# A change to a kernel

A Trainium2 kernel in raw Bass. Each change is traced through the code before it is run; then its result is given, and at the end why.

## The inputs

From the reference program:

~~~python
D_MODEL = 1024
BATCH = 1
SEQ = 256
DEPTH = 2
HEAD_DIM = 64
ROPE_DIM = HEAD_DIM // 4
ROPE_THETA = 500000.0
NORM_EPS = 1e-6
Q_BLOCK = 128
SCALE = HEAD_DIM ** -0.5
NEG = -1e30
FORCE = 1e9
NSA_HEADS = 5
CMP_BLOCK = 32
CMP_STRIDE = 16
CMP_HIDDEN = 128
SLC_BLOCK = 64
SLC_TOPN = 16
WIN = 512
DSA_HEADS = 5
IDX_HEADS = 8
IDX_DIM = 32
IDX_ROPE_DIM = IDX_DIM // 4
DSA_TOPK_MAX = 256
DIL_PAIRS = ((128, 1), (512, 4), (2048, 16))
DIL_HEADS_PER_GROUP = 2
DIL_HEADS = len(DIL_PAIRS) * DIL_HEADS_PER_GROUP
DIL_KEYS = DIL_PAIRS[0][0] // DIL_PAIRS[0][1] + 1
D_MIX = (NSA_HEADS + DSA_HEADS + DIL_HEADS) * HEAD_DIM
D_FF = 2816
CONV_WIDTH = 3
IN_SPLITS = (
    NSA_HEADS * HEAD_DIM,
    HEAD_DIM, HEAD_DIM,
    HEAD_DIM, HEAD_DIM,
    HEAD_DIM, HEAD_DIM,
    3 * NSA_HEADS,
    DSA_HEADS * HEAD_DIM, HEAD_DIM, HEAD_DIM,
    IDX_HEADS * IDX_DIM, IDX_DIM, IDX_HEADS,
    DIL_HEADS * HEAD_DIM, DIL_HEADS * HEAD_DIM, DIL_HEADS * HEAD_DIM,
)
DEPTH_2 = 1
def setup_inputs(seed=0):
    out = dict(first_inputs(seed))
    for name, value in second_inputs(seed + 1).items():
        if name != "x":
            out[name + "_2"] = value
    return out
def setup_inputs(seed=0):
    import zlib
    import numpy as np
    out = dict(_drawn_inputs(seed))
    spreads = {}
    factors = {'cmp_pos': 4.847,
     'conv_b': 3.905,
     'lru_b_a_2': 64.0,
     'lru_b_x_2': 52.181,
     'hgrn_norm_2': 3.982,
     'lru_conv_b_2': 4.097}
    for name, (base, spread) in spreads.items():
        noise = np.random.default_rng([zlib.crc32(name.encode()), seed]).standard_normal(out[name].shape)
        drawn = base * np.exp(spread * noise) if base else spread * noise
        out[name] = jnp.asarray(drawn.astype(out[name].dtype))
    for name, factor in factors.items():
        out[name] = (out[name] * factor).astype(out[name].dtype)
    return out
~~~

## The kernel

This version passes the check below. Parts that the changes do not touch are left out, as marked.

~~~python
from contextlib import ExitStack
from itertools import zip_longest
import numpy as np
import concourse.bass as bass
from concourse import mybir
F32 = mybir.dt.float32
F32R = mybir.dt.float32r
BF16 = mybir.dt.bfloat16
ALU = mybir.AluOpType
ACT = mybir.ActivationFunctionType
AX = mybir.AxisListType
D = 1024
L = 256
# ... lines 14 to 16 left out
CH = 2048
RAW = 4
SPL = 3
AHEAD = SPL - 1
PIECE = 256
FIRST = (128, 184)
# ... lines 23 to 31 left out
    at, n = {}, 0
    for name, w in (("lp", 8), ("lcw", 8), ("lcb", 2), ("psc", 2),
                    ("scw", 6), ("hn", 256), ("wa", 256), ("wx", 256), ("pw", 256), ("rcnt", 512), ("reset", 256)):
        at[name] = (n, w)
# ... lines 36 to 38 left out
    at, n = {"ident": (0, 128), "n10": (128, 8)}, FIRST[0] + 8
    for name, w in (("cosh", 16), ("sinh", 16), ("cosi", 8), ("sini", 8)):
        at[name] = (n, w)
# ... lines 42 to 50 left out
        at[name] = (n, w)
# ... lines 52 to 89 left out
        self.owner, self.sem, self.n, self.at = owner, sem, 0, {}
    def __call__(self, *key):
        self.n += 1
        self.at[key] = self.n
        self.owner.prev = (self.sem, self.n)
# ... lines 95 to 104 left out
        self.e, self.counting, self.seen, self.prev = e, counting, {}, None
    def wait_ge(self, sem, value):
        if self.seen.get(sem.name, 0) < value:
            self.e.wait_ge(sem, value)
            self.seen[sem.name] = value
# ... lines 110 to 114 left out
def program(nc, wst, prm, msk, prm2, gains, lvl, xt, x, out):
    ctx = ExitStack()
    with ctx:
# ... lines 118 to 122 left out
        tile_at = {entry[1:5]: m for m, entry in enumerate(plan)}
        NT = len(plan)
        at, NPRM = param_layout()
        at2, NPRM2 = second_layout()
        raw = sb("raw", [128, RAW, CH])
# ... lines 128 to 133 stand in the diff
        gh = sb("gh", [128, 2, 2, L], F32R)
        gl = sb("gl", [128, 2, 2, L], F32R)
# ... lines 136 to 141 stand in the diff
        gb = sb("gb", [128, D])
        rl = sb("rl", [128, 2, 512])
        E = sb("E", [128, 4, 512])
# ... lines 145 to 149 left out
        cc = sb("cc", [128, 2, L])
        th = sb("th", [128, 2, L])
        lv = sb("lv", [128, 8, 128], mybir.dt.uint16)
        PB = [ctx.enter_context(nc.psum_tensor(f"pb{i}", [128, 512], F32)) for i in range(8)]
# ... lines 154 to 181 left out
        norm_of = {n: nscr[i % 2] for i, n in enumerate(
            [("n1", 0), ("n2", 0), ("n1", 1), ("n2", 1), "final", ("mp", 2), "post1", ("lp", 2), "post2"])}
# ... lines 184 to 220 left out
        pr, cv = M[:, 6:8, :], lf
        ua, uu = (E[:, i, :].rearrange("p (f q) -> p f q", f=2) for i in range(2))
        spread_r = rl[:, 1, 0:L]
# ... lines 224 to 229 stand in the diff
            return (mg[:, 0, :, :], mg[:, 1, :, :]) if b else (gh[:, 0, :, :], gl[:, 0, :, :])
        def mixed_at(b):
            if b < 2:
                return gh[:, b, :, :], gl[:, b, :, :]
# ... lines 234 to 244 left out
            return t + (2 if n else 2 * half)
        MERGEB = ((4, 5), (0, 1))
        TQ, SQ, VQ, GQ, DQ = (Queue() for _ in range(5))
# ... lines 248 to 265 stand in the diff
        s_x, s_ident = sem("s_x"), sem("s_ident")
        s_prm, s_msk, s_out, s_prm2, s_lvl, s_gb = (sem(n) for n in ("s_prm", "s_msk", "s_out", "s_prm2", "s_lvl", "s_gb"))
        s_first, s_half = sem("s_first"), [sem("s_half0"), sem("s_half1")]
# ... lines 269 to 271 left out
        nth = {m: n for n, m in enumerate(order)}
        def landed(m):
            return s_raw[m % RAW], 16 * (m // RAW + 1)
# ... lines 275 to 288 left out
        def lo_of(m):
            return lo_g if on_pool(m) else lo_v
        def lows(m):
            return (lo_g[m], lo_v[m]) if low_shared(m) else (lo_of(m)[m],)
        def is_last(m):
# ... lines 294 to 308 stand in the diff
            return order[n] if n < len(order) else None
        def tiles_before(m):
            return m + AHEAD + RAW
        R, SW, KB, KD, CT = 0, 9, 11, 12, 18
        IQ, IK, KCV, U = 15, 17, 18, 6
        def full(slot, c, scale=1.0):
# ... lines 315 to 374 left out
        DOWNB = {(t, n): 4 + 2 * t + n for t in range(2) for n in range(2)}
        LAST_DOWN = (10, 10, 15)
        TURNB = {"n1": ((2, 3), (4, 5)), "n2": ((2, 3), (6, 7)), "mp": ((2, 3), (0, 1)), "lp": ((2, 3), (4, 5))}
# ... lines 378 to 383 stand in the diff
            if name == "n2":
                return x_new[("out", l), t, h]
            if name == "lp":
                return x_new["post1", t, h]
            return x_new[("down", l - 1), t, h] if l else (s_x, 16)
# ... lines 389 to 394 stand in the diff
            x1, x2 = view[:, :, :, 0:r2], view[:, :, :, r2:2 * r2]
            tb = [w[:, 0:n].rearrange("p (t h r) -> p t h r", t=2, r=r2) for w in room]
            def tab(name):
# ... lines 398 to 405 left out
        def tensor_program(e):
            q = TQ
            free = [None] * 8
            def bank_free(b):
                if free[b] is not None:
                    q.wait_ge(*free[b])
            def weights_ready(m):
                q.wait_ge(*hi[m])
                for low in lows(m):
                    q.wait_ge(*low)
# ... lines 416 to 545 left out
            def wide_by_k(m, banks, ready, high):
                behind = 2
                wh, wl = (w.rearrange("p (k c) -> p k c", k=8) for w in parts(m))
                blocks = [(slice(j * 128, j * 128 + 128), PB[banks[j]]) for j in range(2)]
                weights_ready(m)
                for i in range(8 + behind):
                    if i < 8:
                        q.wait_ge(*high[i])
                        for s, b in blocks:
                            e.matmul(b[:, 0:L], wl[:, i, s], hh[:, i, :], start=False, stop=False)
                    k = i - behind
                    if k >= 0:
                        q.wait_ge(*ready[k])
                        for j, (s, b) in enumerate(blocks):
                            mm = e.matmul(b[:, :], wh[:, k, s], hb2[:, k, :, :].rearrange("p i q -> p (i q)"), start=False,
                                          stop=k == 7)
                            if k == 7:
                                mm.then_inc(*(used(m) if j else half_used(m)))
            def wide(m, banks, ready):
                wh, wl = (w.rearrange("p (k c) -> p k c", k=8) for w in parts(m))
                blocks = [(slice(j * 128, j * 128 + 128), PB[banks[j]]) for j in range(2)]
                q.wait_ge(*hi[m])
                for (s, b), bank in zip(blocks, banks):
                    bank_free(bank)
                    for k in range(7):
                        q.wait_ge(*ready[k])
                        e.matmul(b[:, :], wh[:, k, s], hb2[:, k, :, :].rearrange("p i q -> p (i q)"), start=k == 0, stop=False)
                q.wait_ge(*ready[7])
                q.wait_ge(*lo_of(m)[m])
                for s, b in blocks:
                    for k in range(8):
                        e.matmul(b[:, 0:L], wl[:, k, s], hh[:, k, :], start=False, stop=False)
# ... lines 578 to 583 stand in the diff
                q.wait_ge(*gl_done[m])
                if j == 0:
                    for b in range(4, 8):
                        bank_free(b)
                for t in range(2):
                    s = slice(128 * t, 128 * t + 128)
                    for k in range(2):
                        ah, al = gh[:, j % 2, k, s], gl[:, j % 2, k, s]
                        for n in range(2):
                            o = PB[DOWNB[t, n]][:, :]
                            c = slice(512 * n, 512 * n + 512)
                            e.matmul(o, ah, wh[:, k, c], start=j == 0 and k == 0, stop=False)
                            e.matmul(o, ah, wl[:, k, c], start=False, stop=False)
                            mm = e.matmul(o, al, wh[:, k, c], start=False, stop=last and k == 1)
                    mm.then_inc(*(used(m) if t else half_used(m)))
            def down_quarter(l, t, n):
                j = LAST_DOWN[l]
                m = tile_at[l, "down", j, 0]
                wh, wl = (w.rearrange("p (k c) -> p k c", k=2) for w in parts(m))
                weights_ready(m)
                q.wait_ge(*gl_done[m])
                s, c, o = slice(128 * t, 128 * t + 128), slice(512 * n, 512 * n + 512), PB[DOWNB[t, n]][:, :]
                for k in range(2):
                    e.matmul(o, gh[:, j % 2, k, s], wh[:, k, c], start=False, stop=False)
                    e.matmul(o, gh[:, j % 2, k, s], wl[:, k, c], start=False, stop=False)
                    mm = e.matmul(o, gl[:, j % 2, k, s], wh[:, k, c], start=False, stop=k == 1)
                mm.then_inc(*(used(m) if t and n else half_used(m, t, n)))
                if l < 2:
                    free[DOWNB[t, n]] = x_new[("down", l), t, n]
# ... lines 613 to 698 left out
                a0, u0 = tile_at[l, "up", 0, 0], tile_at[l, "up", 11, 0]
# ... lines 700 to 711 left out
                        wide(tile_at[l, "up", j, 0], (0, 1), n2)
                        wide(tile_at[l, "up", 11 + j, 0], (2, 3), n2)
                        down(tile_at[l, "down", j - 1, 0], j - 1, False)
# ... lines 715 to 940 left out
            def second_block():
# ... lines 942 to 1101 left out
                for (t, n), b in DOWNB.items():
                    free[b] = b_used["post1", t, n]
                lp = [hl_done[("lp", 2), k] for k in range(8)]
                turn_half(("lp", 2), 0, 0)
                turn_half(("lp", 2), 1, 0)
# ... lines 1107 to 1124 stand in the diff
        def scalar_program(e):
            q = SQ
            def split(m):
                if m is None:
                    return
                w = plan[m][5]
                q.wait_ge(*landed(m))
                if slot_before(m) is not None:
                    q.wait_ge(*used[slot_before(m)])
                if is_last(m):
                    e.activation(stacked(m)[:, :, 0, :], raw[:, m % RAW, 0:w].rearrange("p (k c) -> p k c", k=8),
                                 ACT.Copy).then_inc(*hi(m))
                elif in_halves(m):
                    for c, done in ((0, hi("half", m)), (CH // 2, hi(m))):
# ... lines 1139 to 1145 stand in the diff
                q.wait_ge(*stream_ready(n, t, h))
                e.activation(squared(n, t, h), X[:, t, 512 * h:512 * h + 512], ACT.Square, scale=1.0 / 32,
                             accum_out=norm_of[n][:, 2 * t + h:2 * t + h + 1]).then_inc(*squares(n, t, h))
            def square_half(n, h):
                for t in range(2):
                    square(n, t, h)
            def high_half(n, h, gain):
                q.wait_ge(s_prm, 16)
                for b in (2 * h, 2 * h + 1):
                    q.wait_ge(*turned[n, b])
                    for i in range(2):
                        k = 2 * b + i
                        a = e.activation(hh[:, k, :], PB[TURNB[n[0]][h][b % 2]][:, i * L:i * L + L], ACT.Copy,
                                         scale=gain[:, k:k + 1])
                        if n[0] == "lp":
                            a.then_inc(*hh_done(n, "column", k))
                    if n[0] != "lp":
                        a.then_inc(*hh_done(n, b))
            def diagonal(n):
                q.wait_ge(s_ident, 16)
                for t in range(2):
                    q.wait_ge(*powed[n, t])
                    e.activation(PT[:, 0, 128 * t:128 * t + 128], ident, ACT.Copy,
                                 scale=norm_of[n][:, 6 + t:7 + t]).then_inc(*diag(n, t))
            def layer(l):
                def project(b, t, bank):
# ... lines 1172 to 1174 left out
                    e.activation(P[:, t, c0:c0 + w], PB[bank][:, 0:w], ACT.Copy,
                                 scale=norm_of["n1", l][:, 6 + t:7 + t]).then_inc(*proj0(l, b, t))
                def transposed(n):
                    b = PAIRB[n]
                    q.wait_ge(*mm_qk[l, n])
                    for i, (c, w, scale, copies) in enumerate(turn_pairs[n]):
                        for slot, r0, r1, rows in copies:
                            a = e.activation(QT[r1:r1 + rows, slot, :], PB[b][r0:r0 + rows, i * L:i * L + L], ACT.Copy,
                                             scale=scale)
# ... lines 1184 to 1266 left out
                        q.wait_ge(*(used if i else half_used)[tile_at[l, "up", j, 0]])
# ... lines 1268 to 1272 left out
                        q.wait_ge(*gl_done[tile_at[l, "down", j - 1, 0]])
# ... lines 1274 to 1281 left out
                        q.wait_ge(*(used if i else half_used)[tile_at[l, "up", 11 + j, 0]])
# ... lines 1283 to 1289 left out
                        q.wait_ge(*used[tile_at[l, "down", j - 2, 0]])
                    e.activation(gh[:, j % 2, :, :], th[:, :, :], ACT.Copy).then_inc(*gh_done(tile_at[l, "down", j, 0]))
# ... lines 1292 to 1398 left out
            def post_square(n, t, c, done):
                q.wait_ge(*done(t, c))
                e.activation(E[:, 2 * t + c, :], PB[DOWNB[t, c]][:, :], ACT.Square, scale=1.0 / 32,
                             accum_out=norm_of[n][:, 2 * t + c:2 * t + c + 1]).then_inc(*squares(n, t, c))
# ... lines 1403 to 1406 left out
            def second_block():
# ... lines 1408 to 1545 left out
                for n, k in enumerate(BRANCHES):
                    for half in range(2):
                        for qq in gates_of(n == 0, half):
# ... lines 1549 to 1555 left out
                            if n == 0 and qq == 0:
                                q.wait_ge(*mm_small["pool"])
                                q.wait_ge(*dve["pool diff"])
                                for f in range(2):
                                    a = e.activation(s4[:, f, :], PB[6][:, 256 * f:256 * f + 256], ACT.Copy,
                                                     scale=psc[:, f:f + 1])
# ... lines 1562 to 1566 left out
                            for t in range(2) if qq % 2 else ():
# ... lines 1568 to 1570 left out
                                e.activation(GT[:, n % 2, t, 512 * (qq // 2):512 * (qq // 2) + 512],
                                             PB[gate_bank(n, qq // 2, t)][:, :], ACT.Tanh,
                                             scale=0.5).then_inc(*gated(n, qq // 2, t))
# ... lines 1574 to 1587 left out
                ahead(2, "out", 1, 1)
                post_square("post1", 0, 1, summed_by)
                post_square("post1", 1, 1, summed_by)
# ... lines 1591 to 1612 stand in the diff
            layer(1)
            second_block()
        def vector_program(e):
            q = VQ
            def split(m):
                if m is None or on_pool(m):
                    return
                w = plan[m][5]
                q.wait_ge(*hi[m])
# ... lines 1622 to 1629 stand in the diff
                z = norm_of[n]
                e.scalar_tensor_tensor(z[:, 4 + t:5 + t], z[:, 2 * t:2 * t + 1], 1e-6, z[:, 2 * t + 1:2 * t + 2], ALU.add,
                                       ALU.add).then_inc(*mean_sq(n, t))
            def means(n):
                for t in range(2):
                    for h in range(2):
                        q.wait_ge(*squares[n, t, h])
                    mean(n, t)
            def low_part(n, b, gain):
                q.wait_ge(*(hh_done[n, "column", 2 * b + 1] if n[0] == "lp" else hh_done[n, b]))
                for i in range(2):
                    k = 2 * b + i
                    e.scalar_tensor_tensor(hl[:, k, :], PB[TURNB[n[0]][b // 2][b % 2]][:, i * L:i * L + L], gain[:, k:k + 1],
                                           hh[:, k, :].bitcast(F32), ALU.mult, ALU.subtract).then_inc(*hl_done(n, k))
# ... lines 1644 to 1646 left out
            def summed(l, j, i, dst):
                if l < 2:
                    q.wait_ge(*ff_low[l, j, i])
                    e.tensor_tensor(dst, PB[i][:, 0:L], dst, ALU.add).then_inc(*ff_sum(l, j, i))
                    return
                q.wait_ge(*(used if i else half_used)[tile_at[l, "up", j, 0]])
                e.tensor_reduce(dst, PB[2 * (j % 2) + i][:, :].rearrange("p (h q) -> p q h", h=2), AX.X,
                                ALU.add).then_inc(*ff_sum(l, j, i))
# ... lines 1655 to 1956 left out
                        e.tensor_copy(spread_r, PB[4][:, 0:L]).then_inc(*dve(l, "spread"))
# ... lines 1958 to 1981 left out
                    m = tile_at[l, "down", j, 0]
# ... lines 1983 to 2066 left out
            def post_gain(n, t, c, gain_at):
                q.wait_ge(*squares[n, t, c])
                q.wait_ge(s_gb, gain_at)
                cs = slice(512 * c, 512 * c + 512)
                e.tensor_tensor(XN[:, t, cs], PB[DOWNB[t, c]][:, :], gb[:, cs], ALU.mult).then_inc(*b_used(n, t, c))
            def post_add(n, t):
                z = norm_of[n]
                q.wait_ge(*powed[n, t])
                q.wait_ge(*b_used[n, t, 1])
                for c in range(2):
                    cs = slice(512 * c, 512 * c + 512)
                    e.scalar_tensor_tensor(X[:, t, cs], XN[:, t, cs], z[:, 6 + t:7 + t], X[:, t, cs], ALU.mult,
                                           ALU.add).then_inc(*x_new(n, t, c))
# ... lines 2080 to 2082 left out
            def second_block():
# ... lines 2084 to 2119 left out
                e.tensor_copy(spread_r, PB[6][:, 0:L]).then_inc(*dve(2, "spread"))
# ... lines 2121 to 2334 left out
                for n, k in enumerate(BRANCHES):
                    for half in range(2):
# ... lines 2337 to 2354 left out
                        for t in range(2):
# ... lines 2356 to 2364 left out
                            if n:
                                q.wait_ge(*q.prev)
                                e.tensor_tensor(ms, ms, gt, ALU.add).then_inc(*b_used(n, half, t, "sum"))
# ... lines 2368 to 2375 left out
                for t in range(2):
                    q.wait_ge(*squares["post1", t, 1])
                    mean("post1", t)
                    post_gain("post1", t, 1, 32)
                    post_add("post1", t)
                n = ("lp", 2)
                low_half(n, 0, par2("lp"))
# ... lines 2383 to 2417 stand in the diff
            e.memset(kcm, 0.0).then_inc(*dve("kcm"))
            layer(0)
            layer(1)
            second_block()
        def pool_program(e):
            q = GQ
            def split(m):
# ... lines 2425 to 2427 left out
                q.wait_ge(*(hi["half", m] if in_halves(m) else hi[m]))
                if slot_before(m) is not None:
                    q.wait_ge(*used[slot_before(m)])
                for c in range(0, w, PIECE):
                    s = slice(c, c + PIECE)
                    if c == CH // 2 and in_halves(m):
                        q.wait_ge(*hi[m])
                    if is_last(m):
                        k = slice(c // 64, (c + PIECE) // 64)
                        g = e.tensor_tensor(stacked(m)[:, k, 1, :], raw[:, m % RAW, s].rearrange("p (k c) -> p k c", c=64),
                                            stacked(m)[:, k, 0, :].bitcast(F32), ALU.subtract)
                        continue
# ... lines 2440 to 2449 stand in the diff
                n1 = min(nth[tile_at[tile]] + AHEAD, len(order) - 1)
                for n in range(n0, n1 + 1):
                    split(order[n])
                return n1 + 1
            m = 0
            for l in range(2):
# ... lines 2456 to 2467 left out
                e.memset(ones, 1.0).then_inc(*ones_set(l))
                root(("n2", l))
                m = ahead_to(m, l, "down", 10, 0)
            q.wait_ge(*ff_glu[1, 6])
            for zz in (Z[0], rl[:, 0, :]):
                g = e.memset(zz, 0.0)
            g.then_inc(*zero_g("scan"))
            z, zf = norm_of["mp", 2], norm_of["final"]
            for t in range(2):
                q.wait_ge(*mean_sq["both", t])
                e.tensor_tensor(z[:, 6 + t:7 + t], zf[:, 4 + t:5 + t], half[:, 0:1], ALU.pow).then_inc(*powed(("mp", 2), t))
            m = ahead_to(m, 2, "tok", 0, 0)
            for t in range(2):
                q.wait_ge(*mean_sq[("mp", 2), t])
                e.tensor_tensor(zf[:, 6 + t:7 + t], z[:, 4 + t:5 + t], half[:, 0:1], ALU.pow).then_inc(*powed("final", t))
            m = ahead_to(m, 2, "tok", 0, 1)
            m = ahead_to(m, 2, "gate", BRANCHES[2], 1)
            q.wait_ge(*mean_sq["scan"])
            e.tensor_tensor(r8, ss8, half, ALU.pow).then_inc(*powed("scan"))
# ... lines 2487 to 2495 stand in the diff
                e.dma_start(XN[:, h, :].rearrange("p (i c) -> p i c", i=2),
                            xt[2 * h:2 * h + 2].rearrange("i p c -> p i c")).then_inc(s_xt[h], 16)
            def load_halves(m):
# ... lines 2499 to 2502 left out
            def load(m):
                w = plan[m][5]
                if m >= RAW:
                    if is_raw(m - RAW):
                        q.wait_ge(*mm_cmp[m - RAW])
                    else:
                        q.wait_ge(*hi[m - RAW])
                        for low in lows(m - RAW):
                            q.wait_ge(*low)
                e.dma_start(raw[:, m % RAW, 0:w], wst[m, :, 0:w]).then_inc(s_raw[m % RAW], 16)
# ... lines 2513 to 2522 left out
            second = tile_at[1, "up", 2, 0]
            outer = tiles_before(tile_at[2, "out", 0, 0])
            ffn = tiles_before(tile_at[2, "up", 0, 0])
            for m in range(RAW, NT):
                if m == RAW:
                    e.dma_start(mskt[:, :, :], msk).then_inc(s_msk, 16)
                if m == tile_at[0, "up", 0, 0]:
                    e.dma_start(gb[:, :], gains[0]).then_inc(s_gb, 16)
                if m == second:
                    q.wait_ge(*x_new[("out", 1), 1, 1])
                    e.dma_start(PQ[:, 0:NPRM2], prm2).then_inc(s_prm2, 16)
                    e.dma_start(lv[:, :, :], lvl).then_inc(s_lvl, 16)
                if m == outer:
                    q.wait_ge(*b_used["merged", 3])
                    e.dma_start(gb[:, :], gains[1]).then_inc(s_gb, 16)
                if m == ffn:
# ... lines 2539 to 2545 stand in the diff
                    e.dma_start(out[0, 128 * t:128 * t + 128, c], X[:, t, c]).then_inc(s_out, 16)
            q.wait_ge(s_out, 64)
        programs = ((TQ, tensor_program, nc.tensor), (SQ, scalar_program, nc.scalar), (VQ, vector_program, nc.vector),
# ... lines 2549 to 2555 left out
def second_weights(inputs, name, j, k):
# ... lines 2557 to 2565 left out
        return w["w_branch"][j].reshape(2, 128, 2, 512).transpose(2, 0, 1, 3).reshape(4, 128, 512)
    if name == "branch":
        return w["w_branch"][j][:, 512 * k:512 * k + 512].reshape(2, 128, 512)
    if name == "out":
# ... lines 2570 to 2576 stand in the diff
    aq, akc, avc, aks, avs, akw, avw, ag, bq, bk, bv, biq, bik, biw, cq, ck, cv = (
        list(range(o[i], o[i + 1])) for i in range(17))
    cols = [biq, bik, biw, ag, 1, akc, avc, bk, 8, aq, aks, akw, bq, cq, ck, avs, avw, bv, cv]
# ... lines 2580 to 2613 left out
def lay_params(inputs):
    at, n = param_layout()
# ... lines 2616 to 2657 left out
    at, n = second_layout()
# ... lines 2659 to 2704 left out
~~~

## The check

Each version is built for the chip and then run in the instruction-level simulator with its race detector on. The run must end, and the outputs must be finite and agree with the reference within bounds. A version can fail by a data race, a semaphore race, a deadlock, NaN or inf, wrong values, a read of memory that it has not written, or a refusal by the build. The simulator fills memory that was never written with NaN and refuses most reads of bytes that still belong to an earlier tile.

## Change 1, to the kernel above

~~~diff
--- before.py
+++ after.py
@@ -128,6 +128,7 @@
         whi = sb("whi", [128, SPL, CH], F32R)
         wlo = sb("wlo", [128, SPL, CH], F32R)
         X = sb("X", [128, 2, D])
+        xn_at = nc.sbuf_base
         XN = sb("XN", [128, 2, D])
         hb2 = sb("hb2", [128, 8, 2, L], F32R)
         hh, hl = hb2[:, :, 0, :], hb2[:, :, 1, :]
@@ -136,6 +137,7 @@
         mg = sb("mg", [128, 2, 2, L], F32R)
         prmt = sb("prmt", [128, NPRM])
         mskt = sb("mskt", [128, 9, 128], BF16)
+        pq_at = nc.sbuf_base
         PQ = sb("PQ", [128, 2 * PCOLS + ROOM])
         P = PQ[:, 0:2 * PCOLS].rearrange("p (t c) -> p t c", t=2)
         QT = PQ[:, 2 * PCOLS:2 * PCOLS + 21 * L].rearrange("p (j q) -> p j q", q=L)
@@ -224,6 +226,25 @@
         scaled = XN[:, :, :].rearrange("p t (k q) -> p (t k) q", q=L)
         gain_sq = XN[:, 0, :]
         ones = PT[:, 1, 0:128]
+        def again(name, at, cols, dt):
+            return nc.alloc_sbuf_tensor_at(name, [128, cols], dt, offset=at)[:, :]
+        fast_at = pq_at + 232
+        odd_high = again("odd_high", fast_at, 2048, F32R)
+        sums_at = [again(f"sums{i}", fast_at + 8192 + 6144 * i, 1536, F32) for i in range(2)]
+        shared_high = again("shared_high", fast_at + 20480, 1536, F32R)
+        shared_low = again("shared_low", fast_at + 26624, 1536, F32R)
+        odd_low = again("odd_low", fast_at + 32768, 2048, F32R)
+        token_sums = again("token_sums", fast_at + 40960, 512, F32)
+        tokens_high = [again("tokens_high", xn_at, 512, F32R), mg[:, 0, :, :].rearrange("p f q -> p (f q)")]
+        tokens_low = [again("tokens_low", xn_at + 2048, 512, F32R), mg[:, 1, :, :].rearrange("p f q -> p (f q)")]
+        def sums_parts(j):
+            if j == 15:
+                free_slot = split_slot(ups[14])
+                return whi[:, free_slot, 0:1536], wlo[:, free_slot, 0:1536]
+            return shared_high, shared_low
+        PRODUCTB = {1: 5, 2: 6, 4: 7, 3: 4, 5: 1, 6: 2, 7: 3}
+        total_at = {(0, 0): sums_at[0][:, 0:512], (1, 0): sums_at[1][:, 0:512], (1, 1): sums_at[1][:, 512:1024],
+                    (0, 1): sums_at[1][:, 1024:1536]}
         def merged_at(b):
             if b >= 2:
                 return hh[:, 2 * b:2 * b + 2, :], hl[:, 2 * b:2 * b + 2, :]
@@ -248,18 +269,21 @@
         def signals(owner, names):
             return [Signal(owner, sem(n)) for n in names.split()]
         (warm_mm, half_used, used, turned, mm_qk, mm_idx, mm_cmp, mm_kv, mm_cs, mm_score, mm_pt, mm_val, mm_last, mm_ce,
-         mm_small, mm_level, spread) = pe_all = signals(
+         mm_small, mm_level, spread, product) = pe_all = signals(
             TQ, "warm_mm half_used used turned mm_qk mm_idx mm_cmp mm_kv mm_cs mm_score mm_pt mm_val mm_last mm_ce "
-                "mm_small mm_level spread")
+                "mm_small mm_level spread product")
         (hi, squares, diag, hh_done, proj0, qk_a, gate_exp, relu, tanh_h, exped, pt_a, last_v, ce_turned, mix_hh, act,
-         ff_low, ff_cc, ff_tanh, gh_done, gated, normed_a) = act_all = signals(
+         ff_low, ff_cc, ff_tanh, gh_done, gated, normed_a, sums_hi, tokens_hi) = act_all = signals(
             SQ, "hi squares diag hh_done proj0 qk_a gate_exp relu tanh_h exped pt_a last_v ce_turned mix_hh act "
-                "ff_low ff_cc ff_tanh gh_done gated normed_a")
+                "ff_low ff_cc ff_tanh gh_done gated normed_a sums_hi tokens_hi")
         (lo_v, x_new, mean_sq, hl_done, proj1, roped, qk_v, zeroed, pos_done, scored, cmp_v, maxed, normed, selected,
-         mix_hl, pt_v, dve, ff_sum, ff_conv, ff_glu, gl_done, level_w, picked, b_used, divisor) = dve_all = signals(
+         mix_hl, pt_v, dve, ff_sum, ff_conv, ff_glu, gl_done, level_w, picked, b_used, divisor, sums_lo, tokens_sum, tokens_lo,
+         total) = dve_all = signals(
             VQ, "lo_v x_new mean_sq hl_done proj1 roped qk_v zeroed pos_done scored cmp_v maxed normed selected "
-                "mix_hl pt_v dve ff_sum ff_conv ff_glu gl_done level_w picked b_used divisor")
-        lo_g, powed, zero_g, roped_g, ones_set, pool = pool_all = signals(GQ, "lo_g powed zero_g roped_g ones_set pool")
+                "mix_hl pt_v dve ff_sum ff_conv ff_glu gl_done level_w picked b_used divisor sums_lo tokens_sum "
+                "tokens_lo total")
+        lo_g, powed, zero_g, roped_g, ones_set, pool, summed_w, sums_lo_g, gain_g = pool_all = signals(
+            GQ, "lo_g powed zero_g roped_g ones_set pool summed_w sums_lo_g gain_g")
         every = [*pe_all, *act_all, *dve_all, *pool_all]
         s_raw = [sem(f"s_raw{i}") for i in range(RAW)]
         s_xt = [sem("s_xt0"), sem("s_xt1")]
@@ -294,15 +318,29 @@
             return plan[m][1] < 2 and plan[m][2] == "in" and plan[m][3] == 5
         def stacked(m):
             return whi[:, split_slot(m), 0:1024].rearrange("p (k i c) -> p k i c", k=8, i=2)
+        ups = [tile_at[2, "up", j, 0] for j in range(16)]
+        downs = [tile_at[2, "down", j, 0] for j in range(16)]
+        last_out = tile_at[2, "out", 1, 1]
+        ODD_SLOT = 3
         def split_slot(m):
+            if m in ups:
+                return nth[ups[ups.index(m) % 2]] % SPL
+            if m in downs:
+                return ODD_SLOT if downs.index(m) % 2 else nth[last_out] % SPL
             return nth[m] % SPL
         def slot_before(m):
+            if m in ups[2:]:
+                return ups[ups.index(m) - 2]
+            if m in downs:
+                return downs[downs.index(m) - 2] if downs.index(m) > 1 else last_out
             return order[nth[m] - SPL] if nth[m] >= SPL else None
         def proj(l, b, t):
             if t and b not in (2, 3):
                 return proj1[l, b]
             return proj0[l, b, t]
         def parts(m):
+            if split_slot(m) == ODD_SLOT:
+                return odd_high, odd_low
             return whi[:, split_slot(m), :], wlo[:, split_slot(m), :]
         def two_on(*tile):
             n = nth[tile_at[tile]] + AHEAD
@@ -378,6 +416,8 @@
         def squared(n, t, h):
             if n[0] == "mp":
                 return E[:, 2 + t, :] if h else XN[:, 1, 512 * t:512 * t + 512]
+            if n[0] == "lp":
+                return E[:, 2 + t, :] if h else rl[:, t, :]
             return XN[:, t, 512 * h:512 * h + 512]
         def stream_ready(n, t, h):
             name, l = n
@@ -389,6 +429,8 @@
         def last_down(l, t, n):
             m = tile_at[l, "down", LAST_DOWN[l], 0]
             return used[m] if t and n else half_used[m, t, n]
+        def up_bank(j, i):
+            return (0, 1)[i] if j == 0 else (2, 0)[i] if j == 1 else 0
         def rope(e, q, room, step, done, c0, nh, hd, r2, cos, sin):
             n = 2 * nh * r2
             view = P[:, :, c0:c0 + nh * hd].rearrange("p t (h d) -> p t h d", d=hd)
@@ -578,6 +620,54 @@
                 for j, (s, b) in enumerate(blocks):
                     mm = e.matmul(b[:, :], wh[:, 7, s], hb2[:, 7, :, :].rearrange("p i q -> p (i q)"), start=False, stop=True)
                     mm.then_inc(*(used(m) if j else half_used(m)))
+            def wide_block(m, i, bank, ready):
+                wh, wl = (w.rearrange("p (k c) -> p k c", k=8) for w in parts(m))
+                s, b = slice(128 * i, 128 * i + 128), PB[bank]
+                q.wait_ge(*hi[m])
+                bank_free(bank)
+                for k in range(7):
+                    q.wait_ge(*ready[k])
+                    e.matmul(b[:, :], wh[:, k, s], hb2[:, k, :, :].rearrange("p i q -> p (i q)"), start=k == 0, stop=False)
+                q.wait_ge(*ready[7])
+                q.wait_ge(*lo_of(m)[m])
+                for k in range(8):
+                    e.matmul(b[:, 0:L], wl[:, k, s], hh[:, k, :], start=False, stop=False)
+                mm = e.matmul(b[:, :], wh[:, 7, s], hb2[:, 7, :, :].rearrange("p i q -> p (i q)"), start=False, stop=True)
+                mm.then_inc(*(used(m) if i else half_used(m)))
+            def quarter_products(j, *names):
+                m = downs[j]
+                wh, wl = (w.rearrange("p (k c) -> p k c", k=4) for w in parts(m))
+                sh, sl = (w.rearrange("p (k c) -> p k c", k=3) for w in sums_parts(j))
+                ah, al = (g[:, j % 2, :, :].rearrange("p f (t q) -> p t f q", t=2) for g in (gh, gl))
+                th_, tl_ = (g[j % 2].rearrange("p (i q) -> p i q", i=4) for g in (tokens_high, tokens_low))
+                pair = {1: (ah[:, 0, 0, :], al[:, 0, 0, :], wh[:, 0, :], wl[:, 0, :]),
+                        2: (ah[:, 0, 1, :], al[:, 0, 1, :], wh[:, 1, :], wl[:, 1, :]),
+                        4: (ah[:, 1, 1, :], al[:, 1, 1, :], wh[:, 2, :], wl[:, 2, :]),
+                        3: (th_[:, 3, :], tl_[:, 3, :], wh[:, 3, :], wl[:, 3, :]),
+                        5: (th_[:, 1, :], tl_[:, 1, :], sh[:, 0, :], sl[:, 0, :]),
+                        6: (th_[:, 2, :], tl_[:, 2, :], sh[:, 1, :], sl[:, 1, :]),
+                        7: (th_[:, 0, :], tl_[:, 0, :], sh[:, 2, :], sl[:, 2, :])}
+                for n in names:
+                    if n in (1, 2, 4):
+                        weights_ready(m)
+                        q.wait_ge(*gl_done[m])
+                    else:
+                        q.wait_ge(*tokens_lo[j])
+                    if n in (5, 6):
+                        q.wait_ge(*sums_lo[j])
+                    if n == 7:
+                        q.wait_ge(*sums_lo_g[j])
+                    b = PRODUCTB[n]
+                    if j == 0:
+                        bank_free(b)
+                    o, (high, low, w_high, w_low) = PB[b][:, :], pair[n]
+                    e.matmul(o, high, w_high, start=j == 0, stop=False)
+                    e.matmul(o, high, w_low, start=False, stop=False)
+                    mm = e.matmul(o, low, w_high, start=False, stop=j == 15)
+                    if j == 15:
+                        mm.then_inc(*product(n))
+                    elif n == 7:
+                        mm.then_inc(*used(m))
             def down(m, j, last):
                 wh, wl = (w.rearrange("p (k c) -> p k c", k=2) for w in parts(m))
                 weights_ready(m)
@@ -1107,18 +1197,19 @@
                 cleared(0, 1)
                 turn_half(("lp", 2), 0, 1)
                 turn_half(("lp", 2), 1, 1)
-                for j in range(16):
-                    b = 2 * (j % 2)
-                    if j:
-                        wide(tile_at[2, "up", j, 0], (b, b + 1), lp)
-                    else:
-                        wide_by_k(tile_at[2, "up", 0, 0], (0, 1), lp, [hh_done[("lp", 2), "column", k] for k in range(8)])
-                    free[b], free[b + 1] = ff_sum[2, j, 0], ff_sum[2, j, 1]
-                    if j:
-                        down(tile_at[2, "down", j - 1, 0], j - 1, False)
-                for t in range(2):
-                    for n in range(2):
-                        down_quarter(2, t, n)
+                wide_by_k(ups[0], (0, 1), lp, [hh_done[("lp", 2), "column", k] for k in range(8)])
+                for i in range(2):
+                    free[up_bank(0, i)] = ff_low[2, 0, i]
+                for j in range(1, 16):
+                    wide_block(ups[j], 0, up_bank(j, 0), lp)
+                    free[up_bank(j, 0)] = ff_low[2, j, 0]
+                    if j > 1:
+                        quarter_products(j - 2, 3, 5, 6, 7)
+                    wide_block(ups[j], 1, up_bank(j, 1), lp)
+                    free[up_bank(j, 1)] = ff_low[2, j, 1]
+                    quarter_products(j - 1, 1, 2, 4)
+                quarter_products(14, 3, 5, 6, 7)
+                quarter_products(15, 1, 2, 6, 7, 4, 5, 3)
             layer(0)
             layer(1)
             second_block()
@@ -1139,7 +1230,7 @@
                         s = slice(c, c + CH // 2)
                         e.activation(whi[:, split_slot(m), s], raw[:, m % RAW, s], ACT.Copy).then_inc(*done)
                 else:
-                    e.activation(whi[:, split_slot(m), 0:w], raw[:, m % RAW, 0:w], ACT.Copy).then_inc(*hi(m))
+                    e.activation(parts(m)[0][:, 0:w], raw[:, m % RAW, 0:w], ACT.Copy).then_inc(*hi(m))
             def ahead(*tile):
                 split(two_on(*tile))
             def square(n, t, h):
@@ -1591,22 +1682,51 @@
                 n = ("lp", 2)
                 high_half(n, 0, par2("lp"))
                 high_half(n, 1, par2("lp"))
-                for j in range(16):
-                    ahead(2, "up", j, 0)
-                    if j == 0:
-                        square_half(n, 0)
-                        square_half(n, 1)
-                    z = (cc, th)[j % 2][:, :, :]
+                def evict(j, i):
+                    q.wait_ge(*(used if i or not j else half_used)[ups[j]])
+                    if j:
+                        q.wait_ge(*ff_sum[2, j - 1])
+                    e.activation(E[:, i, :], PB[up_bank(j, i)][:, :], ACT.Copy).then_inc(*ff_low(2, j, i))
+                def quarters_high(j):
+                    q.wait_ge(*summed_w[j])
+                    q.wait_ge(*used[slot_before(downs[j])])
+                    e.activation(parts(downs[j])[0], raw[:, downs[j] % RAW, :], ACT.Copy).then_inc(*hi(downs[j]))
+                def sums_high(j):
+                    q.wait_ge(*summed_w[j])
+                    q.wait_ge(*(used[ups[14]] if j == 15 else used[downs[j - 1]] if j else used[last_out]))
+                    e.activation(sums_parts(j)[0], sums_at[j % 2], ACT.Copy).then_inc(*sums_hi(j))
+                def features_high(j):
                     q.wait_ge(*ff_glu[2, j])
                     if j >= 2:
-                        q.wait_ge(*used[tile_at[2, "down", j - 2, 0]])
-                    e.activation(gh[:, j % 2, :, :], z, ACT.Copy).then_inc(*gh_done(tile_at[2, "down", j, 0]))
+                        q.wait_ge(*used[downs[j - 2]])
+                    e.activation(gh[:, j % 2, :, :], (cc, th)[j % 2][:, :, :], ACT.Copy).then_inc(*gh_done(downs[j]))
+                    q.wait_ge(*tokens_sum[j])
+                    e.activation(tokens_high[j % 2], token_sums, ACT.Copy).then_inc(*tokens_hi(j))
+                quarters_high(0)
+                square_half(n, 0)
+                square_half(n, 1)
+                for j in range(16):
                     if j:
-                        ahead(2, "down", j - 1, 0)
-                ahead(2, "down", 15, 0)
-                for t in range(2):
-                    for c in range(2):
-                        post_square("post2", t, c, lambda t, n: last_down(2, t, n))
+                        features_high(j - 1)
+                    evict(j, 0)
+                    if j > 1:
+                        quarters_high(j - 1)
+                    if j:
+                        sums_high(j - 1)
+                    if j == 15:
+                        quarters_high(15)
+                        sums_high(15)
+                    evict(j, 1)
+                    if j < 14:
+                        split(ups[j + 2])
+                features_high(15)
+                q.wait_ge(*product[1])
+                q.wait_ge(*ff_sum[2, 15])
+                e.activation(E[:, 0, :], PB[PRODUCTB[1]][:, :], ACT.Copy).then_inc(*act("first product"))
+                for i, (t, c) in enumerate(((0, 0), (1, 0), (1, 1), (0, 1))):
+                    q.wait_ge(*total[t, c])
+                    e.activation(E[:, 2 + i % 2, :], total_at[t, c], ACT.Square, scale=1.0 / 32,
+                                 accum_out=norm_of["post2"][:, 2 * t + c:2 * t + c + 1]).then_inc(*squares("post2", t, c))
             q.wait_ge(*dve["half"])
             e.activation(nscr[1], half, ACT.Copy).then_inc(*act("first"))
             layer(0)
@@ -1622,8 +1742,8 @@
                 if slot_before(m) is not None:
                     q.wait_ge(*used[slot_before(m)])
                 s = slice(CH // 2 if low_shared(m) else 0, w)
-                e.tensor_tensor(wlo[:, split_slot(m), s], raw[:, m % RAW, s], whi[:, split_slot(m), s].bitcast(F32),
-                                ALU.subtract).then_inc(*lo_v(m))
+                high, low = parts(m)
+                e.tensor_tensor(low[:, s], raw[:, m % RAW, s], high[:, s].bitcast(F32), ALU.subtract).then_inc(*lo_v(m))
             def ahead(*tile):
                 split(two_on(*tile))
             def mean(n, t):
@@ -2383,35 +2503,89 @@
                 low_half(n, 1, par2("lp"))
                 ahead(2, "out", 1, 1)
                 zl = norm_of[n]
-                for j in range(16):
-                    ahead(2, "up", j, 0)
-                    if j == 1:
-                        means(n)
-                        for t in range(2):
-                            q.wait_ge(*mean_sq[n, t])
-                            v = e.scalar_tensor_tensor(zl[:, 6 + t:7 + t], zl[:, 4 + t:5 + t], 1e-6, zl[:, 4 + t:5 + t],
-                                                       ALU.mult, ALU.mult)
-                        v.then_inc(*dve("lp"))
+                def input_scale():
+                    means(n)
+                    for t in range(2):
+                        q.wait_ge(*mean_sq[n, t])
+                        v = e.scalar_tensor_tensor(zl[:, 6 + t:7 + t], zl[:, 4 + t:5 + t], 1e-6, zl[:, 4 + t:5 + t],
+                                                   ALU.mult, ALU.mult)
+                    v.then_inc(*dve("lp"))
+                def sums_low(j):
+                    q.wait_ge(*sums_hi[j])
+                    high, low = sums_parts(j)
+                    e.tensor_tensor(low[:, 0:1024], sums_at[j % 2][:, 0:1024], high[:, 0:1024].bitcast(F32),
+                                    ALU.subtract).then_inc(*sums_lo(j))
+                def hidden_and_sums(j):
                     z = (cc, th)[j % 2][:, :, :]
-                    m = tile_at[2, "down", j, 0]
+                    m = downs[j]
                     for i in range(2):
-                        summed(2, j, i, z[:, i, :])
+                        q.wait_ge(*ff_low[2, j, i])
+                    both = E[:, 0:2, :].rearrange("p f (h q) -> p f h q", h=2)
+                    e.tensor_tensor(z, both[:, :, 0, :], both[:, :, 1, :], ALU.add).then_inc(*ff_sum(2, j))
+                    q.wait_ge(*ff_sum[2, j])
+                    e.scalar_tensor_tensor(z, z, 0.0, z, ALU.max, ALU.mult).then_inc(*ff_glu(2, j))
+                    g = z.rearrange("p f (t q) -> p (f t) q", t=2)
+                    ts = token_sums.rearrange("p (i q) -> p i q", i=4)
+                    if j:
+                        q.wait_ge(*tokens_lo[j - 1])
+                    q.wait_ge(*ff_glu[2, j])
+                    e.tensor_tensor(ts[:, 0:2, :], g[:, 0:2, :], g[:, 1:4:2, :], ALU.subtract).then_inc(*dve())
                     q.wait_ge(*q.prev)
-                    e.scalar_tensor_tensor(z, z, 0.0, z, ALU.max, ALU.mult).then_inc(*ff_glu(2, j))
+                    e.tensor_tensor(ts[:, 2, :], ts[:, 0, :], g[:, 3, :], ALU.add).then_inc(*dve())
+                    q.wait_ge(*q.prev)
+                    e.tensor_tensor(ts[:, 3, :], ts[:, 2, :], g[:, 2, :], ALU.subtract).then_inc(*tokens_sum(j))
                     q.wait_ge(*gh_done[m])
                     e.tensor_tensor(gl[:, j % 2, :, :], z, gh[:, j % 2, :, :].bitcast(F32), ALU.subtract).then_inc(*gl_done(m))
+                    q.wait_ge(*tokens_hi[j])
+                    e.tensor_tensor(tokens_low[j % 2], token_sums, tokens_high[j % 2].bitcast(F32),
+                                    ALU.subtract).then_inc(*tokens_lo(j))
+                split(downs[0])
+                for j in range(16):
+                    if j == 1:
+                        input_scale()
+                    if 0 < j < 15:
+                        split(ups[j + 1])
+                    if j > 1:
+                        split(downs[j - 1])
                     if j:
-                        ahead(2, "down", j - 1, 0)
-                ahead(2, "down", 15, 0)
-                for t in range(2):
-                    post_gain("post2", t, 0, 48)
-                    q.wait_ge(*squares["post2", t, 1])
+                        sums_low(j - 1)
+                    if j == 15:
+                        split(downs[15])
+                        sums_low(15)
+                    hidden_and_sums(j)
+                one, up, upper, side = E[:, 0, :], sums_at[0][:, 512:1024], sums_at[0][:, 1024:1536], E[:, 1, :]
+                def bank(i):
+                    q.wait_ge(*product[i])
+                    return PB[PRODUCTB[i]][:, :]
+                q.wait_ge(*act["first product"])
+                e.tensor_tensor(total_at[0, 0], one, bank(2), ALU.add).then_inc(*total(0, 0))
+                e.tensor_tensor(up, one, bank(6), ALU.add).then_inc(*dve())
+                q.wait_ge(*q.prev)
+                e.tensor_tensor(upper, up, bank(7), ALU.subtract).then_inc(*dve())
+                q.wait_ge(*q.prev)
+                e.tensor_tensor(total_at[1, 0], upper, bank(4), ALU.subtract).then_inc(*total(1, 0))
+                e.tensor_tensor(total_at[1, 1], upper, bank(5), ALU.add).then_inc(*total(1, 1))
+                e.tensor_tensor(side, up, bank(5), ALU.add).then_inc(*dve())
+                q.wait_ge(*q.prev)
+                e.tensor_tensor(total_at[0, 1], side, bank(3), ALU.subtract).then_inc(*total(0, 1))
+                zz = norm_of["post2"]
+                q.wait_ge(s_gb, 48)
+                for t in (1, 0):
+                    q.wait_ge(*total[t, 1])
+                    e.tensor_tensor(XN[:, t, 512:1024], total_at[t, 1], gb[:, 512:1024], ALU.mult).then_inc(*b_used("post2", t, 1))
+                    for c in range(2):
+                        q.wait_ge(*squares["post2", t, c])
                     q.wait_ge(*dve["lp"])
-                    zz = norm_of["post2"]
                     e.scalar_tensor_tensor(zz[:, 4 + t:5 + t], zz[:, 2 * t:2 * t + 1], zl[:, 6 + t:7 + t],
                                            zz[:, 2 * t + 1:2 * t + 2], ALU.add, ALU.add).then_inc(*mean_sq("post2", t))
-                    post_gain("post2", t, 1, 48)
-                    post_add("post2", t)
+                for t in (1, 0):
+                    q.wait_ge(*powed["post2", t])
+                    q.wait_ge(*gain_g[t])
+                    q.wait_ge(*b_used["post2", t, 1])
+                    for c in range(2):
+                        cs = slice(512 * c, 512 * c + 512)
+                        e.scalar_tensor_tensor(X[:, t, cs], XN[:, t, cs], zz[:, 6 + t:7 + t], X[:, t, cs], ALU.mult,
+                                               ALU.add).then_inc(*x_new("post2", t, c))
             e.memset(PT[:, 0, 256:272], 0.0).then_inc(*zeroed("PT"))
             e.memset(PT[:, 1, :], 0.0).then_inc(*dve("warm"))
             e.memset(half, -0.5).then_inc(*dve("half"))
@@ -2440,10 +2614,40 @@
                     g = e.tensor_tensor(wlo[:, split_slot(m), s], raw[:, m % RAW, s], whi[:, split_slot(m), s].bitcast(F32),
                                         ALU.subtract)
                 g.then_inc(*lo_g(m))
-            def root(n):
+            def weight_sums(j):
+                r, o = raw[:, downs[j] % RAW, :], sums_at[j % 2]
+                q.wait_ge(*landed(downs[j]))
+                if j >= 2:
+                    q.wait_ge(*sums_lo[j - 2])
+                    q.wait_ge(*sums_lo_g[j - 2])
+                def pieces(dst, a, b, op):
+                    for c in range(0, 512, PIECE):
+                        g = e.tensor_tensor(dst[:, c:c + PIECE], a[:, c:c + PIECE], b[:, c:c + PIECE], op)
+                    return g
+                pieces(o[:, 0:512], r[:, 1024:1536], r[:, 0:512], ALU.subtract).then_inc(*pool())
+                pieces(o[:, 1024:1536], r[:, 1536:2048], r[:, 1024:1536], ALU.add)
+                q.wait_ge(*q.prev)
+                pieces(o[:, 512:1024], r[:, 1536:2048], o[:, 0:512], ALU.add).then_inc(*pool())
+                q.wait_ge(*q.prev)
+                pieces(r[:, 1024:1536], o[:, 512:1024], r[:, 512:1024], ALU.subtract).then_inc(*summed_w(j))
+            def sums_low(j):
+                high, low = sums_parts(j)
+                q.wait_ge(*sums_hi[j])
+                for c in range(1024, 1536, PIECE):
+                    s = slice(c, c + PIECE)
+                    g = e.tensor_tensor(low[:, s], sums_at[j % 2][:, s], high[:, s].bitcast(F32), ALU.subtract)
+                g.then_inc(*sums_lo_g(j))
+            def post_gain(t):
+                q.wait_ge(s_gb, 48)
+                q.wait_ge(*total[t, 0])
+                for c in range(0, 512, PIECE):
+                    s = slice(c, c + PIECE)
+                    g = e.tensor_tensor(XN[:, t, s], total_at[t, 0][:, s], gb[:, s], ALU.mult)
+                g.then_inc(*gain_g(t))
+            def root(n, tokens=(0, 1)):
                 z = norm_of[n]
                 q.wait_ge(*dve["half"])
-                for t in range(2):
+                for t in tokens:
                     q.wait_ge(*mean_sq[n, t])
                     e.tensor_tensor(z[:, 6 + t:7 + t], z[:, 4 + t:5 + t], half[:, 0:1], ALU.pow).then_inc(*powed(n, t))
             def ahead_to(n0, *tile):
@@ -2487,9 +2691,16 @@
             m = ahead_to(m, 2, "out", 1, 1)
             q.wait_ge(*mm_small["scan", 1])
             e.memset(PT[:, 1, :], 0.0).then_inc(*zero_g("sums"))
+            q.wait_ge(*b_used[3, 1, 1, "sum"])
+            weight_sums(0)
             root("post1")
-            m = ahead_to(m, 2, "down", 15, 0)
-            root("post2")
+            for j in range(16):
+                if j < 15:
+                    weight_sums(j + 1)
+                sums_low(j)
+            for t in range(2):
+                post_gain(t)
+            root("post2", (1, 0))
         def sync_program(e):
             q = DQ
             def load_xt(h):
@@ -2539,7 +2750,7 @@
                     q.wait_ge(*x_new["post1", 1, 1])
                     e.dma_start(gb[:, :], gains[2]).then_inc(s_gb, 16)
                 load(m)
-            for t in range(2):
+            for t in (1, 0):
                 for n in range(2):
                     c = slice(512 * n, 512 * n + 512)
                     q.wait_ge(*x_new["post2", t, n])
@@ -2570,7 +2781,7 @@
         return w["w_out"][512 * k:512 * k + 512, 512 * j:512 * j + 512].reshape(4, 128, 512)
     if name == "up":
         return w["w_up"][:, 256 * j:256 * j + 256].reshape(8, 128, 256)
-    return w["w_down"][256 * j:256 * j + 256].reshape(2, 128, 1024)
+    return w["w_down"][256 * j:256 * j + 256].reshape(2, 128, 2, 512).transpose(2, 0, 1, 3).reshape(4, 128, 512)
 def lay_weights(inputs, plan):
     w_in, w_up, w_down, w_out, cw1 = (np.asarray(inputs[k]) for k in ("w_in", "w_up", "w_down", "w_out", "cmp_w1"))
     o = np.cumsum([0, 320, 64, 64, 64, 64, 64, 64, 15, 320, 64, 64, 256, 32, 8, 384, 384, 384])
~~~

### Trace

1. Hunks in order:
- `xn_at`, `pq_at`: addresses taken before `XN` and `PQ`.
- Alias tensors from `pq_at + 232` (`odd_high`, two `sums_at`, `shared_high/low`, `odd_low`, `token_sums`) and over `XN[:,0,:]`; token parts in `mg`; `PRODUCTB`, `total_at`.
- Ten new signals.
- `split_slot`, `slot_before`, `parts`: layer-2 ups on two slots, downs on one `whi/wlo` slot and `ODD_SLOT`.
- `squared` for "lp" goes to `rl`/`E`; `up_bank` added.
- PE: `wide_block`, `quarter_products`, new FFN loop.
- ACT: evictions into `E`, quarter, sum and token highs, new tail.
- DVE: split through `parts`, new FFN and tail.
- Pool: `weight_sums`, `sums_low`, `post_gain`, root order.
- Output order 1, 0; host layout of layer-2 `w_down`.

2. Does the seven-product scheme give the right product? The host transpose `(2, 0, 1, 3)` makes quarter index 2n+f. Call the quarters e=B(f0,n0), g=B(f1,n0), f=B(f0,n1), h=B(f1,n1); activations a=(t0,f0), b=(t0,f1), c=(t1,f0), d=(t1,f1). `g[:,0:2]-g[:,1:4:2]` gives a-c and c-d; then a-c+d; then a-c+d-b. Pool makes f-e, h+f, h+f-e, and overwrites quarter 2 with h+f-e-g. Products: P1=ae, P2=bg, P3=(a-c+d-b)h, P4=d(h+f-e-g), P5=(c-d)(f-e), P6=(a-c+d)(h+f-e), P7=(a-c)(h+f).
`up-P7` = ce+d(h+f-e). Minus P4: ce+dg. Plus P5: cf+dh. `up+P5-P3` = ae+a(f-e)+bh = af+bh. P1+P2 = ae+bg. All four match `total_at`'s (t,n). The odd-looking `ALU.add` signs are right.

3. Slots. Assume nth(last_out)=k, as the use order up0, up1, down0 implies. up0 is k+1, up1 k+2, and even downs k mod 3: distinct. `slot_before(downs[2])` is `downs[0]`. `slot_before(downs[1])` names `last_out`, an extra but harmless wait. For j=15 `sums_parts` uses ups[14]'s slot, and `sums_high(15)` waits `used[ups[14]]`; ups[15] is in the other slot.

4. PSUM banks. up0 uses 0,1; up1 uses 2,0; later ups use 0. Before up2 block 1, products 3,5,6,7 of j=0 open banks 4,1,2,3. `bank_free(1)` is `ff_low[2,0,1]` and `bank_free(2)` is `ff_low[2,1,0]`. Banks 6 and 7 were freed by `b_used["post1"...]`, which waits on the squares; turn banks 3, 4 and 5 keep the frees that the lp turns set in lines partly left out. Each product owns one bank and its `start` occurs once, at j=0, so the PSUM page's clearing of a whole bank by `first_mm` (Trainium skill, "PSUM") hurts no other group. Up blocks in bank 0 restart only after eviction.

5. Can the FFN loop lock? Iteration j=2: ACT `features_high(1)` needs DVE's `tokens_sum[1]`, which needs `ff_low[2,1,*]`. `evict(2,0)` needs `half_used[ups[2]]`, issued before products 3, 5, 6 and 7 of j=0. `quarters_high(1)` needs `used[last_out]`; `sums_high(1)` needs `used[downs[0]]`, given by product 7 of j=0. That needs `tokens_lo[0]`, `sums_lo[0]` and `sums_lo_g[0]`, none of which waits on ACT past iteration 1. Then `evict(2,1)` follows PE's block 1, whose bank needs `ff_low[2,2,0]`, already issued. No cycle.
Iteration 15: `sums_high(14)` needs `used[downs[13]]`, between PE's two ups[15] blocks. `quarters_high(15)` needs the same. DVE's `sums_low(15)` precedes `hidden_and_sums(15)`, while ACT's `sums_high(15)` precedes `evict(15,1)` and needs only `used[ups[14]]`. It closes.

6. Raw loads. With up0 at a: up_j at a+2j-1 for j≥2, down_j at a+2j+2, down15 at a+31. Loading down3 (a+8) waits `hi`/`lo` of down1, done in ACT/DVE iteration 2. up5 is queued behind it and is first needed at the end of ACT iteration 3. down15 waits on ups[14], split before iteration 14. Pool's in-place write of quarter 2 precedes `summed_w`, which precedes `hi`, which the reload waits on. No premature overwrite and no lock.
Pool's `weight_sums(j)` waits `sums_lo[j-2]`, `sums_lo_g[j-2]`; both come in iteration j-1.

7. Prologue: does Pool's `weight_sums(0)` before `root("post1")` block the post1 norm? It needs down0 at a+2, whose load waits a-2. The sync wait on `x_new["post1",1,1]` sits at `ffn` = a+6, so it is later. Splits of up0 and up1 come from `ahead` on the out tiles (AHEAD=2), kept on ACT and DVE.

8. Removed Pool `ahead_to(m, 2, "down", 15, 0)`: were any of these tiles Pool's, fully or shared? `on_pool` and `low_shared` are left out. If one were, its `lo_g` would have no producer. The printed lines do not show it; the layer-2 `wide` path waits only on `lo_of`, so the ups that took it were not shared. This stays open.

9. Reuse of activation buffers. `gh[:,j%2]` and token highs follow `used[downs[j-2]]`, raised by product 7, the last of that j. `gl` waits `gh_done`, token lows wait `tokens_hi`. `token_sums` is rewritten only after `tokens_lo[j-1]`, hence after ACT read it. DVE's other dependent ops each wait `ff_sum`, `ff_glu` or `q.prev`, as the missing same-engine read-after-write guarantee requires (Trainium skill, "VectorE: DVE Perf Modes"). `E[:,0:2]` is rewritten after `ff_sum[2,j-1]`. `XN[:,0,:]` as tokens starts after post1's adds through PE's turns; "lp" squares moved off it. `mg` was read by PE before ups ran.

10. `sums_at`: Pool's second sum is not signalled itself, but the third op's increment is waited before quarter 2 is overwritten, and each core works on its own 16 partitions (Trainium skill, "GPSIMD Engine Reference"), so no cross-core read arises. ACT reads after `summed_w`. First write to `sums_at[0]` waits `b_used[3,1,1,"sum"]`; what else used those `PQ` bytes is in left-out lines. Likewise the aliases end at 232+43008 = 43240 bytes past `pq_at`, and `ROOM` is not printed. The lp gains at columns 0:8 (32 bytes) lie below 232.

11. Tail. DVE writes `upper` over `sums_at[0][1024:1536]`, which Pool read in `sums_low(14)`. `bank(7)` waits `product[7]`, and PE issued that after waiting `sums_lo_g[14]`; closed. `total_at[0,1]` over Pool's j=15 read closes through `sums_lo_g[15]` the same way. Each DVE add reads one PSUM tensor only. `E[:,0]` is rewritten after `ff_sum[2,15]`. `XN[:,0,0:512]` by Pool waits `total[0,0]`, after PE's j=14 token reads. Final adds wait `powed`, `gain_g` and `b_used`.

12. Weighing: algebra, banks, slots, queue order and tail reuse all close. The riskiest new access is the `upper` write over Pool's operand, closed by `bank(7)` through `q.wait_ge(*sums_lo_g[j])`. Residual doubt is the alias extent, earlier users of `PQ` and the Pool ownership test, all unprinted. The forecast is a pass.

Verdict before the run: it passes the check (chance of passing: 77 in 100).

### Result

The version was refused by the build.

~~~text
AssertionError: SBUF tensor odd_high_49 offset=150664 not aligned to 32
  line 2913, in kernel: program(nc, *args, out)
  line 232, in program: odd_high = again("odd_high", fast_at, 2048, F32R)
  line 230, in again: return nc.alloc_sbuf_tensor_at(name, [128, cols], dt, offset=at)[:, :]
~~~

## Trying a fix

The build refuses the first alias, `odd_high`: its offset 150664 is not a multiple of 32. The printed line is `fast_at = pq_at + 232`, so `pq_at` is 150664 - 232 = 150432 = 32 * 4701, which is aligned. The slip is the added 232 = 7 * 32 + 8. Every other distance from `fast_at` (8192, 14336, 20480, 26624, 32768, 40960) is a multiple of 32, so all seven aliases there share the remainder 8. A repair can supply one aligned base. Both 224 and 256 would do. With 224 the last alias ends at 43232 instead of 43240, so the patch claims nothing beyond the old end, and the `lp` gains in bytes 0 to 31 stay clear. The aliases at `xn_at` and `xn_at + 2048` need only an aligned `xn_at`, which is likely.

~~~diff
--- before.py
+++ after.py
@@ -229,5 +229,5 @@
         def again(name, at, cols, dt):
             return nc.alloc_sbuf_tensor_at(name, [128, cols], dt, offset=at)[:, :]
-        fast_at = pq_at + 232
+        fast_at = pq_at + 224
         odd_high = again("odd_high", fast_at, 2048, F32R)
         sums_at = [again(f"sums{i}", fast_at + 8192 + 6144 * i, 1536, F32) for i in range(2)]
~~~

The base becomes 150656 = 32 * 4708, and each alias above it is aligned too. All keep their sizes and do not overlap one another. The new risk is eight bytes at the lower edge, notably below `sums_at[0]`, which Pool writes early while left-out users of `PQ` may still be live. The refusal also hid everything after the build of this line: the extent of `PQ`, tile ownership on Pool and races. A pass is somewhat more likely than not. Chance of passing: 70 in 100.

The patched version failed with a data race.

~~~text
RaceCondition: Single-core race (core 0)
WRITE(E) without proper synchronization with prior op WRITE(E) which is Activation instruction #798, but this WRITE is only synchronized with Activation instructions through #797.
Prior Instruction I-7785 : ACT Activation wait:S[total]>=1 out=[dt.float32@E_set+1024:[[2048, 128], [1, 512]], dt.float32@sm_set+8:[[1152, 128], [1, 1]]] in=[dt.float32@sums0_50_set:[[1536, 128], [1, 512]], 0, 0.03125, 0] func=ActivationFunctionType.Square  update:S[squares]++1
Current Instruction I-7789 : ACT Activation wait:S[total]>=3 out=[dt.float32@E_set+1024:[[2048, 128], [1, 512]], dt.float32@sm_set+11:[[1152, 128], [1, 1]]] in=[dt.float32@sums1_51_set+512:[[1536, 128], [1, 512]], 0, 0.03125, 0] func=ActivationFunctionType.Square  update:S[squares]++1
~~~

### A second try, on top of the first

The run shows the first fault is gone: the version builds, and a race that the refusal hid now shows. Prior instruction I-7785 and current I-7789 are both ACT squares of the tail, and both write `E_set+1024`, which is `E[:, 2, :]`. The target is `E[:, 2 + i % 2, :]`, so i=2 for (1,1) rewrites the block of i=0 for (0,0), and i=3 rewrites that of i=1. Each waits only for its `total`, raised by DVE, which never waited for those squares. Activation #798, the prior one, is thus uncovered. The change set this off by folding four targets into two. `E[:, 0, :]` and `E[:, 1, :]` hold DVE operands, so the repair supplies a wait for the square two places earlier, in both cases.

~~~diff
--- before.py
+++ after.py
@@ -1726,4 +1726,6 @@
                 for i, (t, c) in enumerate(((0, 0), (1, 0), (1, 1), (0, 1))):
                     q.wait_ge(*total[t, c])
+                    if i > 1:
+                        q.wait_ge(*squares["post2", i - 2, 0])
                     e.activation(E[:, 2 + i % 2, :], total_at[t, c], ACT.Square, scale=1.0 / 32,
                                  accum_out=norm_of["post2"][:, 2 * t + c:2 * t + c + 1]).then_inc(*squares("post2", t, c))
~~~

For i=2 the wait names the square of (0,0), for i=3 that of (1,0), which are exactly the two earlier writers. Both were issued before on ACT and need only totals that DVE raises without waiting for squares, so no lock arises. No count changes and no space is added. The race came almost at the end of ACT's work, and the remaining DVE and Pool tail traces clean. A later race or a wrong value may still be hidden. Chance of passing: 82 in 100.

The patched version passed the check.

The pass confirms both patches together, though not on a chip: aligned aliases, and two ordered pairs of writes. `xn_at`, called likely aligned, was accepted; the worry about left-out users of `PQ` was a guess. "which never waited for those squares" is too wide: DVE later has `q.wait_ge(*squares["post2", t, c])`, after raising every `total`. The second patch removes the reported race by a real wait. It orders two writes of scratch that nothing reads afterwards, so it changes no value of the output.

## Why change 1 failed

The builder requires an SBUF tensor placed at a fixed offset by a call like the one in `again` to start on a multiple of 32 bytes; the rule comes from its message. The Trainium skill's SBUF page asks only for a start at a multiple of the element size, and an offset that is a multiple of 4 meets that. The refusal therefore rests on the builder's stricter rule. Before the change no tensor was placed from `fast_at`.

The second fault has its own rule, which the race message shows: two ACT writes of the same bytes need a synchronisation between them even though one engine issues both. The output of these squares in `E` is not read afterwards; the norm uses the `accum_out` columns, which differ. Before the change `post_square` wrote `E[:, 2 * t + c, :]`, a separate block for each of the four squares, so no such order was needed within the tail.

On a chip. The build refuses this version, so no program exists and nothing reaches a chip.

The trace in hindsight. Step 10 went wrong. It used the constant in "232+43008 = 43240 bytes past `pq_at`" and set the lp gains below 232, but treated the base only as a matter of extent and overlap. It did not ask whether `alloc_sbuf_tensor_at` accepts any byte offset, and step 12 left alignment off its list of doubts. With the builder's rule known, 232 stands out among displacements that are all multiples of 32.

Steps 11 and 12 missed the second fault. Step 11 followed `E[:,0]` but not the index `2 + i % 2`, which takes only two values over four squares, and step 12 counted the tail reuse as closed. Listing the target and the wait of each square would have shown that no printed wait covers the earlier write. The refused build hid this until the first patch, and the patched version adds that wait.

Step 5 also erred in saying that `sums_high(15)` "needs only `used[ups[14]]`". Its first line is `q.wait_ge(*summed_w[j])`, so it needs Pool's `weight_sums(15)` too, which in turn waits for `sums_lo[13]` and `sums_lo_g[13]`.

To carry over. When a change places SBUF tensors by hand with `alloc_sbuf_tensor_at`, take each offset modulo 32, including the constant added to the base, besides checking extent and overlap. Element alignment alone did not satisfy this builder. When an index such as `i % 2` makes a loop reuse a scratch block, find the wait that orders each second write after the first, even on one engine.
